# Moving the streamed weight loads from the sync engine's queue to the scalar engine's queue

A Trainium2 kernel in raw Bass, reviewed for correctness before it was run.

## The reference

~~~python
import jax, jax.numpy as jnp
from jax import lax
import numpy as np
D_MODEL = 2048
BATCH = 1
SEQ = 1024
DEPTH = 1
D_MIX = D_MODEL
HEAD_DIM = 64
RWKV_WIDTH = D_MIX // 2
RWKV_HEADS = RWKV_WIDTH // HEAD_DIM
DECAY_LORA = 64
ICLR_LORA = 64
ATTN_WIDTH = D_MIX - RWKV_WIDTH
ATTN_Q_HEADS = ATTN_WIDTH // HEAD_DIM
GQA_GROUP = 8
ATTN_KV_HEADS = ATTN_Q_HEADS // GQA_GROUP
KV_WIDTH = ATTN_KV_HEADS * HEAD_DIM
WINDOW = 128
BLOCK = 128
RMS_EPS = 1e-5
LNX_EPS = 64e-5
NEG_INF = -1e30
RWKV_COLS = 4 * RWKV_WIDTH + DECAY_LORA + ICLR_LORA
ATTN_COLS = 2 * ATTN_WIDTH + 2 * KV_WIDTH
IN_COLS = RWKV_COLS + ATTN_COLS
kernel_name = "hymba_rwkv7_swa_sink_alibi_block"
def rmsnorm(x, gain):
    xf = x.astype(jnp.float32)
    y = xf * lax.rsqrt(jnp.mean(xf * xf, axis=-1, keepdims=True) + RMS_EPS)
    return (y * gain.astype(jnp.float32)).astype(x.dtype)
def token_shift_lerp(p, mu):
    prev = jnp.pad(p[:, :-1], ((0, 0), (1, 0), (0, 0)))
    return p + (prev - p) * mu
def rwkv7_scan(r, decay, k, v, kk, a):
    B, T, H, N = r.shape
    b = kk * a
    xs = tuple(jnp.swapaxes(t, 0, 1) for t in (r, decay, k, v, kk, b))
    def step(S, inp):
        r_t, w_t, k_t, v_t, kk_t, b_t = inp
        sa = -jnp.einsum('bhvk,bhk->bhv', S, kk_t)
        S = S * w_t[:, :, None, :] + sa[..., None] * b_t[:, :, None, :] + v_t[..., None] * k_t[:, :, None, :]
        y = jnp.einsum('bhvk,bhk->bhv', S, r_t)
        return S, y
    S0 = jnp.zeros((B, H, N, N), jnp.float32)
    _, ys = lax.scan(step, S0, xs)
    return jnp.swapaxes(ys, 0, 1)
def rwkv7_group(p, mu, w0, w_up, a0, a_up, k_k, k_a, r_k, lnx_gain, lnx_bias):
    B, T, _ = p.shape
    H, N = RWKV_HEADS, HEAD_DIM
    p = token_shift_lerp(p, mu)
    cuts = [RWKV_WIDTH, 2 * RWKV_WIDTH, 3 * RWKV_WIDTH, 3 * RWKV_WIDTH + DECAY_LORA,
            3 * RWKV_WIDTH + DECAY_LORA + ICLR_LORA]
    r, k, v, wd, ad, g = jnp.split(p, cuts, axis=-1)
    w_log = -jax.nn.softplus(-(w0 + jnp.tanh(wd) @ w_up)) - 0.5
    decay = jnp.exp(-jnp.exp(w_log))
    a = jax.nn.sigmoid(a0 + ad @ a_up)
    kk = (k * k_k).reshape(B, T, H, N)
    kk = kk / jnp.maximum(jnp.linalg.norm(kk, axis=-1, keepdims=True), 1e-12)
    k = k * (1.0 + (a - 1.0) * k_a)
    rh, kh, vh = (t.reshape(B, T, H, N) for t in (r, k, v))
    y = rwkv7_scan(rh, decay.reshape(B, T, H, N), kh, vh, kk, a.reshape(B, T, H, N))
    mean = jnp.mean(y, axis=-1, keepdims=True)
    var = jnp.mean(jnp.square(y - mean), axis=-1, keepdims=True)
    y = ((y - mean) * lax.rsqrt(var + LNX_EPS)).reshape(B, T, RWKV_WIDTH) * lnx_gain + lnx_bias
    bonus = jnp.sum(rh * kh * r_k, axis=-1, keepdims=True) * vh
    y = y + bonus.reshape(B, T, RWKV_WIDTH)
    return y * jax.nn.silu(g)
def alibi_slopes(n_heads):
    h = jnp.arange(1, n_heads + 1, dtype=jnp.float32)
    return jnp.exp2(-8.0 * h / n_heads)
def swa_sink_alibi_group(p, sinks):
    B, T, _ = p.shape
    nb = T // BLOCK
    cuts = [ATTN_WIDTH, ATTN_WIDTH + KV_WIDTH, ATTN_WIDTH + 2 * KV_WIDTH]
    q, k, v, g = jnp.split(p, cuts, axis=-1)
    qb = q.reshape(B, nb, BLOCK, ATTN_KV_HEADS, GQA_GROUP, HEAD_DIM)
    def band(t):
        tb = t.reshape(B, nb, BLOCK, ATTN_KV_HEADS, HEAD_DIM)
        prev = jnp.concatenate([jnp.zeros_like(tb[:, :1]), tb[:, :-1]], axis=1)
        return jnp.concatenate([prev, tb], axis=2)
    kw, vw = band(k), band(v)
    s = jnp.einsum('bnqhgd,bnkhd->bnhgqk', qb, kw) * (HEAD_DIM ** -0.5)
    qi = jnp.arange(BLOCK)[:, None]
    kj = jnp.arange(2 * BLOCK)[None, :]
    dist = BLOCK + qi - kj
    blk = jnp.arange(nb)[:, None, None]
    valid = (dist >= 0) & (dist < WINDOW) & ((blk - 1) * BLOCK + kj[None] >= 0)
    slopes = alibi_slopes(ATTN_Q_HEADS).reshape(ATTN_KV_HEADS, GQA_GROUP)
    s = s - slopes[:, :, None, None] * dist.astype(jnp.float32)
    s = jnp.where(valid[None, :, None, None], s, NEG_INF)
    sink = jnp.broadcast_to(sinks.reshape(ATTN_KV_HEADS, GQA_GROUP)[None, None, :, :, None, None],
                            s.shape[:-1] + (1,))
    prob = jax.nn.softmax(jnp.concatenate([s, sink], axis=-1), axis=-1)[..., :-1]
    o = jnp.einsum('bnhgqk,bnkhd->bnqhgd', prob, vw).reshape(B, T, ATTN_WIDTH)
    return o * jax.nn.silu(g)
def setup_inputs(seed: int = 0) -> dict:
    key = jax.random.key(seed)
    ks = jax.random.split(key, 20)
    f32 = jnp.float32
    L = DEPTH
    x = jax.random.normal(ks[0], (BATCH, SEQ, D_MODEL), f32)
    norm_gain = 1.0 + 0.05 * jax.random.normal(ks[1], (L, D_MODEL), f32)
    w_in = jax.random.normal(ks[2], (L, D_MODEL, IN_COLS), f32) * D_MODEL ** -0.5
    mu_rwkv = jax.random.uniform(ks[3], (L, RWKV_COLS), f32)
    w0 = jax.random.uniform(ks[4], (L, RWKV_WIDTH), f32, minval=-4.0, maxval=1.0)
    w_up = jax.random.normal(ks[5], (L, DECAY_LORA, RWKV_WIDTH), f32) * 0.5 * DECAY_LORA ** -0.5
    a0 = 0.5 * jax.random.normal(ks[6], (L, RWKV_WIDTH), f32)
    a_up = jax.random.normal(ks[7], (L, ICLR_LORA, RWKV_WIDTH), f32) * 0.5 * ICLR_LORA ** -0.5
    k_k = 0.85 + 0.05 * jax.random.normal(ks[8], (L, RWKV_WIDTH), f32)
    k_a = 1.0 + 0.05 * jax.random.normal(ks[9], (L, RWKV_WIDTH), f32)
    r_k = -0.04 + 0.02 * jax.random.normal(ks[10], (L, RWKV_HEADS, HEAD_DIM), f32)
    lnx_gain = 1.0 + 0.05 * jax.random.normal(ks[11], (L, RWKV_WIDTH), f32)
    lnx_bias = 0.01 * jax.random.normal(ks[12], (L, RWKV_WIDTH), f32)
    attn_sinks = 0.5 * jax.random.normal(ks[13], (L, ATTN_Q_HEADS), f32)
    w_out = jax.random.normal(ks[14], (L, D_MIX, D_MODEL), f32) * D_MIX ** -0.5
    final_gain = 1.0 + 0.05 * jax.random.normal(ks[15], (D_MODEL,), f32)
    return {"x": x, "norm_gain": norm_gain, "w_in": w_in, "mu_rwkv": mu_rwkv, "w0": w0,
            "w_up": w_up, "a0": a0, "a_up": a_up, "k_k": k_k, "k_a": k_a, "r_k": r_k,
            "lnx_gain": lnx_gain, "lnx_bias": lnx_bias, "attn_sinks": attn_sinks,
            "w_out": w_out, "final_gain": final_gain}
def reference(x, norm_gain, w_in, mu_rwkv, w0, w_up, a0, a_up, k_k, k_a, r_k,
              lnx_gain, lnx_bias, attn_sinks, w_out, final_gain):
    f32 = jnp.float32
    for l in range(DEPTH):
        h = rmsnorm(x, norm_gain[l])
        proj = (h @ w_in[l]).astype(f32)
        p_rwkv, p_attn = proj[..., :RWKV_COLS], proj[..., RWKV_COLS:]
        y_rwkv = rwkv7_group(p_rwkv, mu_rwkv[l].astype(f32), w0[l].astype(f32),
                             w_up[l].astype(f32), a0[l].astype(f32), a_up[l].astype(f32),
                             k_k[l].astype(f32), k_a[l].astype(f32), r_k[l].astype(f32),
                             lnx_gain[l].astype(f32), lnx_bias[l].astype(f32))
        y_attn = swa_sink_alibi_group(p_attn, attn_sinks[l].astype(f32))
        mix = jnp.concatenate([y_rwkv, y_attn], axis=-1).astype(x.dtype)
        x = x + mix @ w_out[l]
    return rmsnorm(x, final_gain)
_drawn_inputs = setup_inputs
def setup_inputs(seed=0):
    import zlib
    import numpy as np
    out = dict(_drawn_inputs(seed))
    spreads = {}
    factors = {'w_up': 4.345,
     'k_k': 32.098,
     'k_a': 3.496,
     'r_k': 4.218,
     'lnx_gain': 3.563,
     'lnx_bias': 26.272,
     'attn_sinks': 6.888}
    for name, (base, spread) in spreads.items():
        noise = np.random.default_rng([zlib.crc32(name.encode()), seed]).standard_normal(out[name].shape)
        drawn = base * np.exp(spread * noise) if base else spread * noise
        out[name] = __import__('jax').numpy.asarray(drawn.astype(out[name].dtype))
    for name, factor in factors.items():
        out[name] = (out[name] * factor).astype(out[name].dtype)
    return out
~~~

## The kernel before

This version passed the check below.

Parts that the change does not touch are left out, as marked.

~~~python
import math
from contextlib import ExitStack
import concourse.bass as bass
import numpy as np
from concourse import mybir
F32 = mybir.dt.float32
F32R = mybir.dt.float32r
U8 = mybir.dt.uint8
ALU = mybir.AluOpType
ACT = mybir.ActivationFunctionType
AX = mybir.AxisListType.X
P = 128
T = 1024
D = 2048
KC = D // P
HD = 64
PAIRS = 8
HEADS = 2 * PAIRS
LORA = 64
RW = PAIRS * P
AW = PAIRS * P
KVW = 2 * HD
RWKV_COLS = 4 * RW + 2 * LORA
TILES = (RWKV_COLS + 2 * AW + 2 * KVW) // P
C = 64
BT = 128
SUB = 32
SETS = 4
OWN = SUB // SETS
HALF = T // 2
SB = BT // 2
KEYS = BT + SB
NB = HALF // BT
NCH = HALF // C
BH = 2 * NB
QK = KC // 4
DECAY = math.exp(-0.5)
RMS_EPS = 1e-5
LNX_EPS = 64e-5
PRE = 3
PER = 6
SPAN = 4 * PER
INTERVALS = 2 * PAIRS
H1 = PRE + PER * PAIRS
OUT0 = 2 * H1
OUT1 = OUT0 + KC
ROWS = 4 * OUT1
CBS = D // HALF
TBS = HALF // P
PASSES = [(cb, range(TBS)) for cb in range(CBS - 1)] + [(CBS - 1, (0, 1)), (CBS - 1, (2, 3))]
LAST_UNITS = 4
QUARTERS = ROWS + KC * len(PASSES)
PIECES = [(cb, tb) for cb, tbs in PASSES for tb in tbs]
ADDED_AT = [ROWS + KC * (at + 1) + 1 + 2 * i for at, (_, tbs) in enumerate(PASSES[:-1]) for i in range(len(tbs))]
FIRST_SCALED = ADDED_AT[-1] + 1
WIDE, WIDE_RAW = 3 * ((ROWS + KC) // 3 + 1), 6
FIRST = (0, H1, OUT0, OUT1)
RAW, SPLIT, STAGE, SECOND = 3, 5, 5, 3
TAIL = 38
PLACES = 2 * 2 * 2 * (HALF // BT)
EARLY = 8
K_T, V_T, Q_T, GA_T, R_T, G_T = range(6)
PAR = ["mu_r", "mu_k", "mu_v", "mu_g", "w0", "a0", "k_k", "k_a", "r_k", "gain", "bias"]
NPAR = len(PAR)
CONSTS = {}
# ... lines 66 to 70 left out
CONST_COLS = _at
# ... lines 72 to 88 left out
def base(i):
    return 4 * PRE + SPAN * i + (4 * PRE if i >= PAIRS else 0)
def last_of_half(i):
    return i % PAIRS == PAIRS - 1
# ... lines 93 to 96 left out
IN_TURN = tuple(s - 2 for s in FIRST[1:])
START = 4 * PRE
def quarter_at(gq):
    if gq < START:
        part_, s = divmod(gq, PRE)
        return s, part_
    s, part_ = divmod(gq, 4)
    for first in IN_TURN:
        if first <= s < first + 2:
            part_, second = divmod(gq - 4 * first, 2)
            return first + second, part_
    return s, part_
def done(s):
    if s < PRE:
        return START - PRE + s + 1
    return 4 * s + (7 if s in IN_TURN else 4)
def bank_of(s):
    return (6, 7, 4)[s] if s < PRE else s % 2
def values_before(ph):
    return (0, PAIRS - 1, INTERVALS - 1, INTERVALS)[ph]
# ... lines 117 to 126 left out
TURNS = ((0, 0), (1, 1), (0, 1), (1, 0))
def many(ap, n):
    return ap.unsqueeze(1).broadcast_to([ap.shape[0], n, ap.shape[1]])
def program(nc, io, scr):
    with ExitStack() as ctx:
        def sb(name, shape, dt=F32):
            return ctx.enter_context(nc.sbuf_tensor(name, shape, dt))
# ... lines 134 to 136 left out
        def sem(name):
            return ctx.enter_context(nc.semaphore(name))
# ... lines 139 to 143 left out
        x_lo = sb("x_lo", [P, KC, HALF], F32R)
        w_raw = [sb(f"w_raw{i}", [P, QK * P]) for i in range(RAW)]
        w_hi = [sb(f"w_hi{i}", [P, QK * P], F32R) for i in range(SPLIT)]
        w_lo = [sb(f"w_lo{i}", [P, QK * P], F32R) for i in range(SPLIT)]
        own_stage = [sb(f"stage{i}", [P, HALF]) for i in range(3)]
        w_raw += own_stage
        work = sb("work", [P, 8, HALF])
        k, a, s1, sw, grow, r, g, sig = (work[:, i] for i in range(8))
# ... lines 152 to 230 left out
        psum = ctx.enter_context(nc.psum_tensor("psum", [P, 8, HALF], F32))
        par1_landed, consts_landed, par_landed = sem("par1_landed"), sem("consts_landed"), sem("par_landed")
        sinks_landed, fgain_landed = sem("sinks_landed"), sem("fgain_landed")
        ident_landed = sem("ident_landed")
        w_landed = [sem(f"w_landed{i}") for i in range(WIDE_RAW)]
        x_landed = [sem(f"x_landed{i}") for i in range(STAGE)]
        second_landed = [sem(f"second_landed{i}") for i in range(SECOND)]
        second_squared = sem("second_squared")
        up_landed = [sem(f"up_landed{i}") for i in range(2)]
        w_high, w_ready, w_used, tile_read = sem("w_high"), sem("w_ready"), sem("w_used"), sem("tile_read")
        x_high, x_ready, first_squared = sem("x_high"), sem("x_ready"), sem("first_squared")
        first_mean, first_diagonal = sem("first_mean"), sem("first_diagonal")
        first_landed = [sem(f"first_landed{b}") for b in range(NB)]
# ... lines 244 to 276 left out
        c_squared, c_summed, mean_done, c_rooted = (sem("c_squared"), sem("c_summed"), sem("mean_done"),
                                                    sem("c_rooted"))
        scaled, out_stored = sem("scaled"), sem("out_stored")
        row_gain_landed = sem("row_gain_landed")
        row_in_landed = [sem(f"row_in_landed{i}") for i in range(2)]
        row_read, row_squared, row_gained = sem("row_read"), sem("row_squared"), sem("row_gained")
        row_full, row_summed, row_rooted, row_inverted = (sem("row_full"), sem("row_summed"), sem("row_rooted"),
                                                          sem("row_inverted"))
        scaled_by_act, scaled_by_dve = sem("scaled_by_act"), sem("scaled_by_dve")
        steps, pool_steps = sem("steps"), sem("pool_steps")
        inited, pool_inited = sem("inited"), sem("pool_inited")
        apart = sem("apart")
        def raw_of(gq):
            if gq < WIDE:
                return gq % RAW, gq // RAW + 1
            turn_, slot = divmod(gq - WIDE, WIDE_RAW)
            return slot, turn_ + 1 + (WIDE // RAW if slot < RAW else 0)
        def loaded_by(gq):
            return min(QUARTERS - 1, gq + 6 + (WIDE_RAW - RAW if gq + 6 >= WIDE else 0))
        def const(name):
            return cst[:, slice(*CONSTS[name])]
        def p(n, name):
            at = PAR.index(name)
            return par[:, n, at:at + 1]
        def current(gq):
            return [(j, gq - base(j)) for j in range(INTERVALS + 1) if 0 <= gq - base(j) < TAIL]
        def chunk_pair(gq):
            for ph in range(1, 4):
                pair = gq - (4 * FIRST[ph] - 6)
                if 0 <= pair < KC // 2:
                    return ph, 2 * pair, 2
            return None
        with nc.Block() as block:
            @block.sync
            def _(sp):
                def load_w(gq):
                    slot = raw_of(gq)[0]
                    if gq >= WIDE + WIDE_RAW:
                        sp.wait_ge(w_ready, gq - WIDE_RAW + 1)
                    elif slot >= RAW:
                        sp.wait_ge(x_ready, 4 * KC)
                    elif gq >= RAW:
                        sp.wait_ge(w_ready, gq - RAW + 1)
                    if gq < ROWS:
                        s, part_ = quarter_at(gq)
                        src = io["w_in"][s % H1, part_] if s < OUT0 else io["w_out"][s - OUT0, part_]
                    else:
                        at, c = divmod(gq - ROWS, KC)
                        src = io["w_rows"][PASSES[at][0], c]
                    sp.dma_start(w_raw[slot][:], src).then_inc(w_landed[slot], 16)
                def load_x(ph, c):
                    x = 16 * ph + c
                    if x >= STAGE:
                        sp.wait_ge(x_ready, x - STAGE + 1)
                    if ph in (1, 2) and x % STAGE >= 3:
                        sp.wait_ge(kk_read, PAIRS * ph)
                    if ph and x % STAGE < 3:
                        sp.wait_ge(o_full, values_before(ph))
                    if ph == 3:
                        sp.wait_ge(s_full, 2 * INTERVALS)
                    cols = slice((ph % 2) * HALF, (ph % 2 + 1) * HALF)
                    if ph < 2:
                        src = io["x_t"][c, :, cols]
                    else:
                        if c < PAIRS:
                            sp.wait_ge(mix_stored, 16 * (PAIRS * (ph - 2) + c + 1))
                        else:
                            sp.wait_ge(mixa_stored, 16 * (PAIRS * (ph - 2) + c - PAIRS + 1))
                        src = scr["MIX"][c, :, cols]
                    sp.dma_start(stage[ph][x % STAGE], src).then_inc(x_landed[x % STAGE], 16)
                def load_first_rows(b):
                    if b == 3:
                        sp.wait_ge(first_squared, 1)
                    sp.dma_start(first_rows[b], io["x_rows"][b * P:(b + 1) * P]).then_inc(first_landed[b], 16)
                def load_second(c):
                    if c == 0:
                        sp.wait_ge(first_squared, NB)
                    if c >= SECOND:
                        sp.wait_ge(second_squared, c - SECOND + 1)
                    sp.dma_start(second[c % SECOND], io["x_t"][c, :, HALF:]).then_inc(second_landed[c % SECOND], 16)
                def load_up(j):
                    if j >= 2:
                        sp.wait_ge(lora_done, 2 * (j - 2) + 2)
                    sp.dma_start(lora_up[j % 2][:], io["lora_up"][j % PAIRS]).then_inc(up_landed[j % 2], 16)
                def recurrence(i, at):
                    if at == 2:
# ... lines 363 to 392 left out
                    if at == 13:
# ... lines 394 to 396 left out
                        for hh in range(2):
                            for x in range(2):
                                first = HD * hh + SUB * x
                                sp.dma_start(xt[first:first + SUB, :, SUB * x:SUB * (x + 1)], rows[x, hh]
                                             ).then_inc(xt_back, 16)
                    h, n = divmod(i, PAIRS)
                    cols = slice(h * HALF, (h + 1) * HALF)
                    if at == 20:
                        sp.wait_ge(mixa_ready, i + 1)
                        sp.dma_start(scr["MIX"][PAIRS + n, :, cols], sa[:]).then_inc(mixa_stored, 16)
                    if at == 35:
                        sp.wait_ge(mix_ready, i + 1)
                        sp.dma_start(scr["MIX"][n, :, cols], ym[:].rearrange("p m t -> p (m t)")
                                     ).then_inc(mix_stored, 16)
                def residual(u):
                    if u >= 2:
                        sp.wait_ge(tile_read, OUT0 + u - 1)
                    else:
                        sp.wait_ge(rkr_ready, INTERVALS)
                        sp.wait_ge(lora_done, 2 * INTERVALS)
                        sp.wait_ge(exps, INTERVALS)
                    sp.dma_start(x_in[u % 2], io["x_t"][u, :, 0:HALF]).then_inc(xin_landed[u % 2], 16)
                def store(t):
                    sp.wait_ge(scaled, t + 1)
                    sp.dma_start(io["out"][t], xn[0][t]).then_inc(out_stored, 16)
                def residual_rows(n):
                    cb, tb = PIECES[n]
                    if n < 2:
                        sp.wait_ge(tile_read, OUT0 + KC)
                    else:
                        sp.wait_ge(row_read, n - 1)
                    sp.dma_start(x_in[n % 2], io["x_rows"][HALF + tb * P:HALF + (tb + 1) * P, cb * HALF:(cb + 1) * HALF]
                                 ).then_inc(row_in_landed[n % 2], 16)
                def store_rows(tb, cb):
                    if cb < 2:
                        sp.wait_ge(scaled_by_act, 2 * tb + cb + 1)
                    else:
                        sp.wait_ge(scaled_by_dve, 2 * tb + cb - 1)
                    sp.dma_start(io["out_rows"][tb * P:(tb + 1) * P, cb * HALF:(cb + 1) * HALF], row_piece[tb][cb]
                                 ).then_inc(out_stored, 16)
                for part_ in range(4):
                    load_w(PRE * part_)
                    for c in range(4 * part_, 4 * part_ + 4):
                        load_x(0, c)
                    for s in range(1, PRE):
                        load_w(PRE * part_ + s)
                    if part_ < 3:
                        load_first_rows(part_)
                load_first_rows(3)
                load_up(0)
                load_up(1)
                for gq in range(QUARTERS):
                    for ahead in range(loaded_by(gq - 1) + 1, loaded_by(gq) + 1):
                        if ahead >= START:
                            load_w(ahead)
                    if 12 <= gq < 12 + KC:
                        load_second(gq - 12)
                    for j, at in current(gq):
                        if j >= 1:
                            recurrence(j - 1, at)
                        if j + 2 < INTERVALS and at == 3:
                            load_up(j + 2)
                    following = chunk_pair(gq + 1)
                    if following:
                        ph, first, count = following
                        for c in range(first, first + count):
                            load_x(ph, c)
                    u = gq // 4 - OUT0
                    if 0 <= u < KC and gq % 4 == 0:
                        residual(u)
                    if gq == ROWS + 4:
                        sp.wait_ge(x_ready, 4 * KC)
                        sp.dma_start(gain_row, io["gain_row"]).then_inc(row_gain_landed, 16)
                    if gq == ROWS + KC - 4:
                        residual_rows(0)
                        residual_rows(1)
                    if gq - 1 in ADDED_AT:
                        residual_rows(ADDED_AT.index(gq - 1) + 2)
                    if gq >= ROWS + 9 and gq - ROWS - 9 < KC:
                        store(gq - ROWS - 9)
                    if gq >= QUARTERS - 2 * CBS:
                        store_rows(*divmod(gq - (QUARTERS - 2 * CBS), CBS))
                for tb, cb in ((2, 0), (2, 2), (2, 1), (2, 3), (3, 0), (3, 2), (3, 1), (3, 3)):
                    store_rows(tb, cb)
                sp.wait_ge(out_stored, 16 * 2 * KC)
            @block.gpsimd
            def _(pool):
                count = [0]
                def then(ins):
                    ins.then_inc(pool_steps, 1)
# ... lines 487 to 518 left out
                        pool.wait_ge(bonus_read, INTERVALS)
                        then(nc.gpsimd.tensor_copy(c_acc[:], c_sq[u % 2]))
                    else:
                        then(nc.gpsimd.tensor_tensor(c_acc[:], c_acc[:], c_sq[u % 2], ALU.add))
                    pool.sem_inc(c_summed, 1)
                def gain_rows(cb):
                    pool.wait_ge(row_gain_landed, 16)
                    for tb in range(TBS):
                        pool.wait_ge(row_squared, TBS * cb + tb + 1)
                        piece = row_piece[tb][cb]
                        nc.gpsimd.tensor_tensor(piece, piece, gain_row[:, cb * HALF:(cb + 1) * HALF], ALU.mult
                                                ).then_inc(row_gained, 1)
                nc.gpsimd.memset(xt[:], 0.0)
                nc.gpsimd.memset(state[:], 0.0)
                nc.gpsimd.memset(kw[:, :, 0:BT], 0.0)
                nc.gpsimd.memset(vs[:], 0.0)
                then(nc.gpsimd.memset(va[:, 0], 0.0))
                pool.sem_inc(pool_inited, 1)
                for gq in range(QUARTERS):
                    for j, at in current(gq):
                        if j >= 1:
                            if at == 4:
                                inverses(j - 1)
                            if at == 14:
                                clear(j - 1)
                    for u in range(KC):
                        if gq == done(OUT0 + u) + 1:
                            accumulate(u)
                    for at in range(CBS - 1):
                        if gq == ROWS + KC * (at + 1):
                            gain_rows(at)
            @block.scalar
            def _(act):
                def copy(dst, src, scale=1.0):
                    return nc.scalar.activation(dst, src, ACT.Copy, scale=scale)
                def high(gq):
                    slot, times = raw_of(gq)
                    act.wait_ge(w_landed[slot], 16 * times)
                    if gq >= SPLIT:
                        act.wait_ge(w_used, gq - SPLIT + 1)
                    copy(w_hi[gq % SPLIT][:], w_raw[slot][:]).then_inc(w_high, 1)
                def slices(ph, begin, count):
                    if ph:
                        act.wait_ge(w_used, 4 * (FIRST[ph] - 2) + 2 * (begin // 4) + 2)
                    for c in range(begin, begin + count):
                        x = 16 * ph + c
                        act.wait_ge(x_landed[x % STAGE], 16 * (x // STAGE + 1))
                        scale = par1[:, c:c + 1] if ph < 2 else 1.0
                        copy(x_hi[:, c], stage[ph][x % STAGE], scale).then_inc(x_high, 1)
                def square_first(b):
                    act.wait_ge(first_landed[b], 16)
                    nc.scalar.activation(first_rows[b], first_rows[b], ACT.Square, accum_out=first_sums[:, b:b + 1]
                                         ).then_inc(first_squared, 1)
                def square_second(c):
                    act.wait_ge(second_landed[c % SECOND], 16 * (c // SECOND + 1))
                    if c >= 2:
                        act.wait_ge(sq_added, c - 1)
                    nc.scalar.activation(second_sq[c % 2], second[c % SECOND], ACT.Square).then_inc(second_squared, 1)
                def prepare(gq):
                    if gq == START - 3:
                        act.wait_ge(first_mean, 1)
                        nc.scalar.activation(rms[0][:], psum[:, 2], ACT.Sqrt, bias=eps[:, 0:1]).then_inc(rooted, 1)
                    if gq == 32:
                        act.wait_ge(ms_done, 1)
                        nc.scalar.activation(rms[1][:], psum[:, 4], ACT.Sqrt, bias=eps[:, 0:1]).then_inc(rooted, 1)
                    if 14 <= gq < 14 + KC:
                        square_second(gq - 14)
                    if gq in (START, 4 * H1 + 6):
                        h = gq // (4 * H1)
                        act.wait_ge(lora_ready, 2 * h + 1)
                        nc.scalar.activation(lora[0:LORA], lora[0:LORA], ACT.Tanh).then_inc(lora_ready, 1)
                    if gq in (base(0) + 5, base(PAIRS) + 5):
                        h = gq // (4 * H1)
                        act.wait_ge(va_full, h + 1)
                        copy(va[:, 1 + NB * h:1 + NB * (h + 1)].rearrange("p b d -> p (b d)"), psum[:, 3]
# ... lines 594 to 630 left out
                def turned_p(i, rnd):
                    act.wait_ge(pt_full, 2 * i + rnd + 1)
                    if rnd == 0:
                        act.wait_ge(o_full, i)
                        act.wait_ge(x_ready, KC * slices_before(i))
                    copy(turned[rnd][0], psum[:, 6, 0:2 * KEYS])
                    copy(turned[rnd][1], psum[:, 7, 0:2 * KEYS]).then_inc(pt_read, 1)
# ... lines 638 to 694 left out
                def square(u):
                    act.wait_ge(tile_read, OUT0 + u + 1)
                    if u >= 2:
                        act.wait_ge(c_summed, u - 1)
# ... lines 699 to 709 left out
                    nc.scalar.activation(c_sq[n % 2], row_piece[tb][cb], ACT.Square,
                                         accum_out=row_sums[:, tb, cb:cb + 1]).then_inc(row_squared, 1)
                def root_rows(tb):
                    act.wait_ge(row_summed, tb + 1)
                    nc.scalar.activation(row_inv[:, tb:tb + 1], row_inv[:, tb:tb + 1], ACT.Sqrt, bias=eps[:, 0:1],
                                         scale=1.0 / D).then_inc(row_rooted, 1)
                def scale_rows(tb):
                    act.wait_ge(row_inverted, tb + 1)
                    act.wait_ge(row_gained, TBS * (CBS - 1))
                    for cb in range(2):
                        copy(row_piece[tb][cb], row_piece[tb][cb], row_inv[:, tb:tb + 1]).then_inc(scaled_by_act, 1)
                nc.scalar.dma_start(par1[:], io["par1"]).then_inc(par1_landed, 16)
                act.wait_ge(inited, 1)
                copy(part[:, 0:2], eps[:])
                for part_ in range(4):
                    high(PRE * part_)
                    if part_ == 0:
                        act.wait_ge(par1_landed, 16)
                    slices(0, 4 * part_, 4)
                    for s in range(1, PRE):
                        high(PRE * part_ + s)
                    if part_ == 0:
                        nc.scalar.dma_start(cst[:], io["consts"]).then_inc(consts_landed, 16)
                        nc.scalar.dma_start(par[:], io["par"]).then_inc(par_landed, 16)
                        nc.scalar.dma_start(sinks[:], io["sinks"]).then_inc(sinks_landed, 16)
                        nc.scalar.dma_start(fgain[:], io["final_gain"]).then_inc(fgain_landed, 16)
                        nc.scalar.dma_start(sub_ident[:], io["sub_ident"]).then_inc(ident_landed, 16)
                    else:
                        square_first(part_ - 1)
                square_first(3)
                act.wait_ge(fgain_landed, 16)
                for gq in range(QUARTERS):
                    for j, at in current(gq):
                        if j >= 1 and 21 <= at < 25:
                            chain(j - 1, 2 * (at - 21) + 1)
                    if START <= gq + 4 < QUARTERS:
                        high(gq + 4)
                    for j, at in current(gq):
                        if j >= 1 and 20 <= at < 24:
                            chain(j - 1, 2 * (at - 20))
                        if j >= 1 and at == 18:
                            values_by_chunk(j - 1)
                    pair = chunk_pair(gq)
                    if pair:
                        slices(*pair)
                    prepare(gq)
                    for j, at in current(gq):
                        if j >= 1:
                            recurrence(j - 1, at)
                        if j < INTERVALS:
                            channels(j, at)
                    for u in range(KC):
                        if gq == done(OUT0 + u) + 1:
                            square(u)
                    if gq == ROWS + 5:
                        root()
                    if gq in ADDED_AT:
                        square_rows(ADDED_AT.index(gq))
                    if gq == FIRST_SCALED:
                        root_rows(0)
                        root_rows(1)
                    if gq - FIRST_SCALED in (1, 2):
                        scale_rows(gq - FIRST_SCALED - 1)
                for tb in (2, 3):
                    square_rows(PIECES.index((CBS - 1, tb)))
                    root_rows(tb)
                    scale_rows(tb)
            @block.vector
            def _(dve):
                count = [0]
                def then(ins):
# ... lines 781 to 783 left out
                def low(gq):
                    dve.wait_ge(w_high, gq + 1)
                    nc.vector.tensor_tensor(w_lo[gq % SPLIT][:], w_raw[raw_of(gq)[0]][:], w_hi[gq % SPLIT][:].bitcast(F32),
                                            ALU.subtract).then_inc(w_ready, 1)
                def slices(ph, begin, count):
                    for c in range(begin, begin + count):
                        x = 16 * ph + c
                        dve.wait_ge(x_high, x + 1)
                        src, hi = stage[ph][x % STAGE], x_hi[:, c].bitcast(F32)
                        if ph < 2:
                            ins = nc.vector.scalar_tensor_tensor(x_lo[:, c], src, par1[:, c:c + 1], hi,
                                                                 ALU.mult, ALU.subtract)
                        else:
                            ins = nc.vector.tensor_tensor(x_lo[:, c], src, hi, ALU.subtract)
                        ins.then_inc(x_ready, 1)
                def read_tile(s, dst, scale=None):
                    dve.wait_ge(w_used, done(s))
                    if scale is None:
                        then(nc.vector.tensor_tensor(dst, psum[:, bank_of(s)], rms[s // H1][:], ALU.mult))
                    else:
                        then(nc.vector.scalar_tensor_tensor(dst, psum[:, bank_of(s)], scale, rms[s // H1][:],
                                                            ALU.mult, ALU.mult))
                    dve.sem_inc(tile_read, 1)
# ... lines 807 to 818 left out
                def prepare(gq):
                    h, at = divmod(gq, 4 * H1)
                    if h > 1:
                        return
                    s = h * H1
                    if 14 <= gq < 14 + KC:
                        c = gq - 14
# ... lines 826 to 831 left out
                    if gq == 36:
                        dve.wait_ge(rooted, 2)
                        then(nc.vector.reciprocal(rms[1][:], rms[1][:]))
                    if gq == START - 4:
                        dve.wait_ge(first_squared, NB)
                        nc.vector.tensor_tensor(first_spread[:].rearrange("p (b t) -> p b t", b=NB),
                                                many(const("ident"), NB),
                                                first_sums.unsqueeze(2).broadcast_to([P, NB, P]), ALU.mult
                                                ).then_inc(first_diagonal, 1)
                    if gq == START - 3:
                        dve.wait_ge(rooted, 1)
                        then(nc.vector.reciprocal(rms[0][:], rms[0][:]))
                    if at == (5 if h else START - 1):
                        shifted(s, h, 4 * PAIRS, lora[:], par1[:, KC:KC + 1])
                        dve.sem_inc(lora_ready, 1)
                    if at == (8 if h else START):
                        dve.wait_ge(w_used, done(s + 1))
                        if h == 0:
                            dve.wait_ge(pool_inited, 1)
                        cols = slice(BT + h * HALF, BT + (h + 1) * HALF)
                        for kv in range(2):
                            src = slice(kv * HD, (kv + 1) * HD)
                            for half in range(2):
                                then(nc.vector.tensor_tensor(kw[half * HD:(half + 1) * HD, kv, cols],
                                                             psum[src, bank_of(s + 1)], rms[h][src], ALU.mult))
                        dve.sem_inc(tile_read, 1)
                    if at == (12 if h else START + 1):
                        read_tile(s + 2, raw[:, 1:HALF + 1])
                        dve.sem_inc(va_raw, 1)
                def channels(j, at):
                    h, n = divmod(j, PAIRS)
                    chunks = "p (b c t) -> p b c t"
                    if at == 3:
# ... lines 865 to 957 left out
                def softmax_scores(i, rnd):
                    h, n = divmod(i, PAIRS)
                    dve.wait_ge(s_full, 2 * i + rnd + 1)
                    if rnd:
# ... lines 962 to 991 left out
                def between_blocks(i):
                    h, n = divmod(i, PAIRS)
                    kv = slice((n // 4) * HD, (n // 4 + 1) * HD)
                    if n == 0:
# ... lines 996 to 1097 left out
                def add(u):
                    dve.wait_ge(w_used, done(OUT0 + u))
                    dve.wait_ge(xin_landed[u % 2], 16 * (u // 2 + 1))
                    nc.vector.tensor_tensor(xn[0][u], psum[:, bank_of(OUT0 + u)], x_in[u % 2], ALU.add
                                            ).then_inc(tile_read, 1)
                def invert():
# ... lines 1104 to 1140 left out
                for part_ in range(4):
                    low(PRE * part_)
                    if part_ == 0:
                        dve.wait_ge(par1_landed, 16)
                    slices(0, 4 * part_, 4)
                    for s in range(1, PRE):
                        low(PRE * part_ + s)
                dve.wait_ge(consts_landed, 16)
                dve.wait_ge(par_landed, 16)
# ... lines 1150 to 1152 left out
                for gq in range(QUARTERS):
                    for j, at in current(gq):
                        if j >= 1 and at == 8:
                            softmax_norm(j - 1, 0)
                        if j >= 1 and at == 16:
                            level(j - 1, 0)
                    if START <= gq + 4 < QUARTERS:
                        low(gq + 4)
                    for j, at in current(gq):
# ... lines 1162 to 1179 left out
                    for u in range(KC):
                        if gq == done(OUT0 + u):
                            add(u)
                    if gq == ROWS + 7:
                        dve.wait_ge(fgain_landed, 16)
                        invert()
                    if 0 <= gq - ROWS - 8 < KC:
                        scale(gq - ROWS - 8)
                    if gq in ADDED_AT:
                        dve.wait_ge(w_used, ROWS + KC * ((gq - ROWS) // KC))
                        add_rows(ADDED_AT.index(gq))
                    if gq == FIRST_SCALED:
# ... lines 1192 to 1209 left out
            def _(pe):
                def turn(dst, src):
                    return nc.tensor.transpose(dst, src, const("ident"))
                def quarter(gq, between):
                    s, part_ = quarter_at(gq)
                    if part_ == 0 and s >= PRE + 2:
                        pe.wait_ge(tile_read, s - 1)
                    pe.wait_ge(w_ready, gq + 1)
                    for kk in range(QK):
                        c = QK * part_ + kk
                        if s in FIRST:
                            pe.wait_ge(x_ready, 16 * FIRST.index(s) + c + 1)
                        if kk == 2:
                            between()
# ... lines 1224 to 1299 left out
                def scores(i, rnd):
                    h, n = divmod(i, PAIRS)
                    if rnd == 0:
                        pe.wait_ge(t_read, 3 * i + 2)
# ... lines 1304 to 1328 left out
                def values(i):
                    h, n = divmod(i, PAIRS)
                    kv = slice((n // 4) * HD, (n // 4 + 1) * HD)
                    pe.wait_ge(pt_read, 2 * i + 2)
# ... lines 1333 to 1483 left out
                def rows(gq):
                    at, c = divmod(gq - ROWS, KC)
                    cb, tbs = PASSES[at]
                    if gq == ROWS:
                        pe.wait_ge(yt_read, INTERVALS)
                        pe.wait_ge(y_read, INTERVALS)
                        pe.wait_ge(h_read, INTERVALS)
                        pe.wait_ge(state_new, NCH * INTERVALS)
                    if at == 0:
                        pe.wait_ge(x_ready, 3 * KC + c + 1)
                    if at == 1 and c == 0:
                        pe.wait_ge(tile_read, OUT0 + KC)
                        pe.wait_ge(c_rooted, 1)
                    if at in (2, 3) and c == 0:
                        pe.wait_ge(row_read, TBS * (at - 1))
                    pe.wait_ge(w_ready, gq + 1)
                    for tb in tbs:
                        mm = row_products(gq, tb, c, cb)
                    mm.then_inc(w_used, 1)
                def last_rows():
                    cb, tbs = PASSES[-1]
                    pe.wait_ge(w_ready, QUARTERS)
                    for tb in tbs:
                        for n in range(LAST_UNITS, 0, -1):
                            mm = row_products(QUARTERS - n, tb, KC - n, cb)
                        mm.then_inc(row_full, 1)
                for gq in range(QUARTERS - LAST_UNITS):
                    for j, at in current(gq):
                        if j >= 1:
                            recurrence(j - 1, at)
                        if j < INTERVALS:
                            channels(j, at)
                    if gq == START:
                        pe.wait_ge(consts_landed, 16)
                        pe.wait_ge(first_diagonal, 1)
                        nc.tensor.matmul(psum[:, 2], const("mean"), first_spread[:], start=True, stop=True
                                         ).then_inc(first_mean, 1)
                    if gq == 31:
                        pe.wait_ge(sq_added, KC)
                        nc.tensor.matmul(psum[:, 4], const("mean"), sq_sum, start=True, stop=True).then_inc(ms_done, 1)
                    if gq == ROWS + 4:
                        pe.wait_ge(c_summed, KC)
                        nc.tensor.matmul(psum[:, 2], const("mean"), c_acc[:], start=True, stop=True
                                         ).then_inc(mean_done, 1)
                    def between():
                        for j, at in current(gq):
                            if j >= 1 and 20 <= at < 24:
                                chain(j - 1, 2 * (at - 20))
                    if gq < ROWS:
                        quarter(gq, between)
                    else:
                        rows(gq)
                last_rows()
SCRATCH = {
# ... lines 1538 to 1540 left out
def layout(inputs):
# ... lines 1542 to 1560 left out
    out = {
        "x_t": x_t,
        "w_in": tiles(a["w_in"][0], starts),
        "w_out": tiles(a["w_out"][0], range(0, D, P)),
        "par": par,
        "par1": np.concatenate([channels(a["norm_gain"][0], KC), mu[3 * RW:3 * RW + 2 * LORA, None]], axis=1),
        "w_rows": a["w_out"][0].reshape(KC, P, CBS, HALF).transpose(2, 0, 1, 3),
        "x_rows": a["x"][0],
        "gain_row": np.broadcast_to(a["final_gain"], (P, D)),
# ... lines 1570 to 1576 left out
def kernel(**inputs):
# ... lines 1578 to 1581 left out
    io = {name: nc.dram_tensor(f"in_{name}", arrays[f"in_{name}"].shape, F32, kind="ExternalInput").ap()
          for name in (n[3:] for n in arrays)}
    scr = {name: nc.dram_tensor(f"scratch_{name}", shape, F32).ap() for name, shape in SCRATCH.items()}
    io["out"] = nc.dram_tensor("out", (KC, P, HALF), F32, kind="ExternalOutput").ap()
    io["out_rows"] = nc.dram_tensor("out_rows", (HALF, D), F32, kind="ExternalOutput").ap()
    program(nc, io, scr)
    r = run_bass_kernel_spmd(nc, [arrays], core_ids=[0])
    first = np.asarray(r.results[0]["out"]).reshape(D, HALF).T
    return np.concatenate([first, np.asarray(r.results[0]["out_rows"]).reshape(HALF, D)])[None]
~~~

## The change

Weight quarters after the first twelve are now issued by the scalar engine, which also splits them, so the sync engine's stream keeps activations, residuals, recurrence traffic and stores. The first twelve quarters stay on sync as `load_first_w`, interleaved with the first x slices. Inside the scalar loop each iteration issues the loads that `loaded_by` calls for just before `high(gq + 4)`, with the same buffer rotation and the same `w_ready` / `x_ready` guards. A weight load should then no longer queue behind unrelated waits on sync.

~~~diff
--- before.py
+++ after.py
@@ -308,23 +308,13 @@
             return None
         with nc.Block() as block:
             @block.sync
             def _(sp):
-                def load_w(gq):
-                    slot = raw_of(gq)[0]
-                    if gq >= WIDE + WIDE_RAW:
-                        sp.wait_ge(w_ready, gq - WIDE_RAW + 1)
-                    elif slot >= RAW:
-                        sp.wait_ge(x_ready, 4 * KC)
-                    elif gq >= RAW:
+                def load_first_w(gq):
+                    if gq >= RAW:
                         sp.wait_ge(w_ready, gq - RAW + 1)
-                    if gq < ROWS:
-                        s, part_ = quarter_at(gq)
-                        src = io["w_in"][s % H1, part_] if s < OUT0 else io["w_out"][s - OUT0, part_]
-                    else:
-                        at, c = divmod(gq - ROWS, KC)
-                        src = io["w_rows"][PASSES[at][0], c]
-                    sp.dma_start(w_raw[slot][:], src).then_inc(w_landed[slot], 16)
+                    s, part_ = quarter_at(gq)
+                    sp.dma_start(w_raw[gq % RAW][:], io["w_in"][s, part_]).then_inc(w_landed[gq % RAW], 16)
                 def load_x(ph, c):
                     x = 16 * ph + c
                     if x >= STAGE:
                         sp.wait_ge(x_ready, x - STAGE + 1)
@@ -434,22 +424,19 @@
                         sp.wait_ge(scaled_by_dve, 2 * tb + cb - 1)
                     sp.dma_start(io["out_rows"][tb * P:(tb + 1) * P, cb * HALF:(cb + 1) * HALF], row_piece[tb][cb]
                                  ).then_inc(out_stored, 16)
                 for part_ in range(4):
-                    load_w(PRE * part_)
+                    load_first_w(PRE * part_)
                     for c in range(4 * part_, 4 * part_ + 4):
                         load_x(0, c)
                     for s in range(1, PRE):
-                        load_w(PRE * part_ + s)
+                        load_first_w(PRE * part_ + s)
                     if part_ < 3:
                         load_first_rows(part_)
                 load_first_rows(3)
                 load_up(0)
                 load_up(1)
                 for gq in range(QUARTERS):
-                    for ahead in range(loaded_by(gq - 1) + 1, loaded_by(gq) + 1):
-                        if ahead >= START:
-                            load_w(ahead)
                     if 12 <= gq < 12 + KC:
                         load_second(gq - 12)
                     for j, at in current(gq):
                         if j >= 1:
@@ -550,8 +537,23 @@
             @block.scalar
             def _(act):
                 def copy(dst, src, scale=1.0):
                     return nc.scalar.activation(dst, src, ACT.Copy, scale=scale)
+                def load_w(gq):
+                    slot = raw_of(gq)[0]
+                    if gq >= WIDE + WIDE_RAW:
+                        act.wait_ge(w_ready, gq - WIDE_RAW + 1)
+                    elif slot >= RAW:
+                        act.wait_ge(x_ready, 4 * KC)
+                    else:
+                        act.wait_ge(w_ready, gq - RAW + 1)
+                    if gq < ROWS:
+                        s, part_ = quarter_at(gq)
+                        src = io["w_in"][s % H1, part_] if s < OUT0 else io["w_out"][s - OUT0, part_]
+                    else:
+                        at, c = divmod(gq - ROWS, KC)
+                        src = io["w_rows"][PASSES[at][0], c]
+                    nc.scalar.dma_start(w_raw[slot][:], src).then_inc(w_landed[slot], 16)
                 def high(gq):
                     slot, times = raw_of(gq)
                     act.wait_ge(w_landed[slot], 16 * times)
                     if gq >= SPLIT:
@@ -741,8 +743,11 @@
                 for gq in range(QUARTERS):
                     for j, at in current(gq):
                         if j >= 1 and 21 <= at < 25:
                             chain(j - 1, 2 * (at - 21) + 1)
+                    for ahead in range(loaded_by(gq - 1) + 1, loaded_by(gq) + 1):
+                        if ahead >= START:
+                            load_w(ahead)
                     if START <= gq + 4 < QUARTERS:
                         high(gq + 4)
                     for j, at in current(gq):
                         if j >= 1 and 20 <= at < 24:
~~~

## The check

The check is the build for the chip, then a run in the instruction-level simulator with its race detector on. The run must end, and the outputs must be finite and agree with the reference within bounds. The ways it can end:

A. it passes
B. a data race: two accesses to the same memory (SBUF, PSUM or DRAM) that nothing orders, a PSUM bank conflict among them
C. a semaphore race: a wait that different increments can meet, or an increment or clear that is not ordered with a wait and can change what the wait sees
D. deadlock or hang: instructions wait on each other for ever, whether the build finds the cycle, the simulator stops, or the run times out
E. NaN or inf turns up in an output or on the way
F. wrong values: finite, but they differ from the reference by more than the check allows
G. a read of memory that was never written or still holds another tile's data, or an access out of bounds
H. the build refuses the kernel: no space, an operand or instruction that the hardware rules do not allow, or a check of the builder such as low-precision accumulation
I. the chip stops the program with an error

## The review, before the run

**Structure.** The slots, the sources and the `w_landed` counts are unchanged. What changes is the stream that executes the waits. SP only issued DMAs, so a wait on `w_ready` there could stay open until DVE caught up. ACT is itself a producer for `w_ready`: `high` increments `w_high`, `low` waits `dve.wait_ge(w_high, gq + 1)`, and only `low` in the code shown increments `w_ready`. Every wait in the moved `load_w` must therefore be satisfiable by `high` calls that precede it in ACT's program.

**Hand-over from SP to ACT.** `PRE = 3` and `START = 12`. Twelve `high` and `low` calls run in the preambles. ACT's first load is quarter 12 at `gq = 6`, waiting `w_ready >= 10`. Quarter 13 waits for 11 and quarter 14 waits for 12. All are met by the preamble. Dropping the `gq >= RAW` test is safe because `ahead >= 12`.

**`w_landed` with two issuing queues.** Load 12 uses slot 0. `w_ready >= 10` means `low(9)` ran, which needed `high(9)`, which waited for 64 on that slot. SP's increments are complete before ACT's start, so no semaphore race.

**Slot reuse.** The wait for `low(gq - 3)` covers both readers of the slot, ACT's copy and DVE's subtract. The extra slots 3 to 5 are `own_stage`. Their wait `x_ready >= 64` follows the phase 3 slices, which end at iteration 473. It carries SP's earlier `o_full` and `s_full` waits transitively. No overwrite is seen.

**Steady state, narrow ring.** Iteration `gq` loads `gq + 6` and waits `w_ready >= gq + 4`, meaning `low(gq + 3)`. Its `high(gq + 3)` was issued in ACT iteration `gq - 1`. That closes with exactly one iteration of slack.

**Change to the wide ring.** Numbers:
- `H1 = 51`, `OUT0 = 102`, `OUT1 = 118`, `ROWS = 472`.
- `WIDE = 3 * (488 // 3 + 1) = 489`, `WIDE_RAW = 6`, `QUARTERS = 552`.
- `loaded_by(482) = 488`, because 488 is below `WIDE`.
- `loaded_by(483) = 483 + 6 + 3 = 492`.

Iteration 483 therefore issues four loads: 489, 490, 491 and 492. All of them come before `high(gq + 4)`, which is `high(487)`.
- Load 489 has slot 0 and waits `w_ready >= 487`. `low(486)` follows `high(486)` from ACT iteration 482, so this passes.
- Load 490 has slot 1. It is below `WIDE + WIDE_RAW = 495` and its slot is below `RAW`, so it takes the `else` branch: `act.wait_ge(w_ready, gq - RAW + 1)`, value 488.
- The 488th increment is `low(487)`, which needs `w_high >= 488`, which is `high(487)`. ACT issues that only after this wait.

ACT waits for DVE, and DVE waits for ACT. Load 491 would need 489, that is `high(488)` from the next iteration. On SP the same burst was harmless, because ACT went on to issue `high(487)` and `high(488)` by itself. Nothing shown raises `w_ready` any other way. PE then stalls at `pe.wait_ge(w_ready, gq + 1)` for quarter 487, and SP stalls on later stores.

After the switch the steady wait would again be `gq + 9 - 6 + 1 = gq + 4`. Only the switching iteration is broken, but execution cannot pass it.

**Other suspicions.** SP no longer gets incidental pacing from `w_ready`. The transfers shown keep their own guards: `x_ready` and `kk_read` in `load_x`, `tile_read` and `row_read` for residuals, `scaled` for stores. The omitted recurrence DMAs cannot be fully closed from this text. Before the switch, ACT's added dependence on DVE reaches only as far as `low(gq + 3)` in iteration `gq - 1`. ACT already depended on PE quarter `gq - 1` through `w_used`. Arithmetic, shapes and layouts are untouched.

**Least trusted place.** The burst of four loads at `gq = 483`, placed ahead of `high(487)` in the same in-order stream.

Chances: A 3%, B 3%, C 1%, D 91%, E 0.5%, F 0.5%, G 0.5%, H 0.4%, I 0.1%.

Forecast: D

## The result

The version deadlocked.

~~~text
DeadlockException: Deadlock detected!
simulate(): machine quiescent with 45 timeline(s) still parked — deadlock:
  core 0 I-12909: parked on SemWait { wait: SyncWait { sync_type: semaphore, id: 123, ant_name: Some("w_high"), wait_mode: sem_ge_imm, wait_value: Some(488), wait_reg: None }, receive_overhead_ns: 7 }
  core 0 I-12910: parked on DeviceAcquire { device: Engine { engine: DVE, component: WAIT_STAGE }, role: OTHER, parts: DeviceParts { mask: 65535, mode: 0 } }
  core 0 I-12912: parked on DeviceAcquire { device: Engine { engine: DVE, component: WAIT_STAGE }, role: OTHER, parts: DeviceParts { mask: 65535, mode: 0 } }
  core 0 I-12913: parked on DeviceAcquire { device: Engine { engine: DVE, component: WAIT_STAGE }, role: OTHER, parts: DeviceParts { mask: 65535, mode: 0 } }
  core 0 I-12915: parked on DeviceAcquire { device: Engine { engine: DVE, component: WAIT_STAGE }, role: OTHER, parts: DeviceParts { mask: 65535, mode: 0 } }
  core 0 I-12916: parked on DeviceAcquire { device: Engine { engine: DVE, component: WAIT_STAGE }, role: OTHER, parts: DeviceParts { mask: 65535, mode: 0 } }
  core 0 I-12918: parked on DeviceAcquire { device: Engine { engine: DVE, component: WAIT_STAGE }, role: OTHER, parts: DeviceParts { mask: 65535, mode: 0 } }
  core 0 I-12919: parked on DeviceAcquire { device: Engine { engine: DVE, component: WAIT_STAGE }, role: OTHER, parts: DeviceParts { mask: 65535, mode: 0 } }
  core 0 I-12921: parked on DeviceAcquire { device: Engine { engine: DVE, component: WAIT_STAGE }, role: OTHER, parts: DeviceParts { mask: 65535, mode: 0 } }
  core 0 I-12927: parked on DeviceAcquire { device: Engine { engine: DVE, component: ISSUE_QUEUE }, role: OTHER, parts: DeviceParts { mask: 65535, mode: 0 } }
  core 0 I-24768: parked on DeviceAcquire { device: Engine { engine: PE, component: WAIT_STAGE }, role: OTHER, parts: DeviceParts { mask: 65535, mode: 0 } }
  core 0 I-24768: parked on SemWait { wait: SyncWait { sync_type: semaphore, id: 124, ant_name: Some("w_ready"), wait_mode: sem_ge_imm, wait_value: Some(488), wait_reg: None }, receive_overhead_ns: 29 }
  core 0 I-24769: parked on DeviceAcquire { device: Engine { engine: PE, component: WAIT_STAGE }, role: OTHER, parts: DeviceParts { mask: 65535, mode: 0 } }
  core 0 I-24770: parked on DeviceAcquire { device: Engine { engine: PE, component: WAIT_STAGE }, role: OTHER, parts: DeviceParts { mask: 65535, mode: 0 } }
  core 0 I-24771: parked on DeviceAcquire { device: Engine { engine: PE, component: WAIT_STAGE }, role: OTHER, part
~~~

## The repair

A later version passed the same check. Against the failing version:

~~~diff
--- before.py
+++ after.py
@@ -286,19 +286,19 @@
         steps, pool_steps = sem("steps"), sem("pool_steps")
         inited, pool_inited = sem("inited"), sem("pool_inited")
         apart = sem("apart")
         def raw_of(gq):
             if gq < WIDE:
                 return gq % RAW, gq // RAW + 1
             turn_, slot = divmod(gq - WIDE, WIDE_RAW)
             return slot, turn_ + 1 + (WIDE // RAW if slot < RAW else 0)
         def loaded_by(gq):
-            return min(QUARTERS - 1, gq + 6 + (WIDE_RAW - RAW if gq + 6 >= WIDE else 0))
+            return min(QUARTERS - 1, gq + 6 + (WIDE_RAW - RAW if gq + 6 >= WIDE + RAW - 1 else 0))
         def const(name):
             return cst[:, slice(*CONSTS[name])]
         def p(n, name):
             at = PAR.index(name)
             return par[:, n, at:at + 1]
         def current(gq):
             return [(j, gq - base(j)) for j in range(INTERVALS + 1) if 0 <= gq - base(j) < TAIL]
         def chunk_pair(gq):
             for ph in range(1, 4):
~~~

## Why

The change moved the weight-load waits after the first twelve quarters from SP's stream into ACT's, but kept the schedule in `loaded_by`. ACT is a link in the chain that satisfies those waits.

**The chain.** In the ACT loop the moved lines stand before the split of the same iteration:

- `for ahead in range(loaded_by(gq - 1) + 1, loaded_by(gq) + 1):` with `load_w(ahead)`
- then `high(gq + 4)`, which increments `w_high`

On DVE, `low` waits `dve.wait_ge(w_high, gq + 1)` and then increments `w_ready`. From iteration 8 on (before that the twelve preamble splits suffice), in iteration `gq`, before its own `high`, ACT has issued splits up to `high(gq + 3)`. So `w_ready` can reach `gq + 4` and no more. Any load in that iteration that asks for more can never be met.

**Narrow ring.** Load `gq + 6` waits `gq + 6 - RAW + 1 = gq + 4`, which is exactly the limit from iteration 8 until the ring widens.

**The jump.** `WIDE` is 489 and `WIDE_RAW - RAW` is 3. `loaded_by(482)` is 488. `loaded_by(483)` is 483 + 6 + 3 = 492, so iteration 483 issues loads 489 to 492. The limit there is 487.

- Load 489 is in slot 0 and asks for 487. It can pass.
- Load 490 is in slot 1. It is below 495 and its slot is below `RAW`, so it takes `act.wait_ge(w_ready, gq - RAW + 1)` with value 488.

In code order ACT stands at load 490 in iteration 483. `high(487)` is later in the same iteration. DVE's `low(487)` waits `w_high >= 488`, which is that `high(487)`. ACT's wait needs the increment of `low(487)`. ACT waits for DVE and DVE waits for ACT.

**The tool message.** I-12909 is parked on `w_high` with `wait_value: Some(488)`, which is `low(487)`. The DVE entries behind it wait for the engine's wait stage and issue queue. The entry I-24768 asks `w_ready` for 488, printed beside PE's wait stage. That fits `pe.wait_ge(w_ready, gq + 1)` for quarter 487. The list breaks off, and no entry in the printed part names ACT.

On SP the same burst passed. SP could park on load 490 while ACT went on to `high(487)` and `high(488)`.

**The repair.** One expression changes: `gq + 6 >= WIDE` becomes `gq + 6 >= WIDE + RAW - 1`, that is 491. The extra three loads move from iteration 483 to iteration 485.

- Iteration 483 issues load 489, asking for 487 against a limit of 487.
- Iteration 484 issues load 490, asking for 488 against 488.
- Iteration 485 issues loads 491 to 494. Load 491 asks for 489 against 489. Loads 492 to 494 are in slots 3 to 5 and wait only for `x_ready >= 64`. The last phase 3 slices come at iteration 473.
- Iteration 486 issues load 495, asking for 495 - 6 + 1 = 490 against 490.

From there the steady wait is again `gq + 4`. The three narrow slots are taken over one per iteration, and the jump falls on the loads that need no new split. This cures the cycle. It drops no wait, and the loads stay on ACT. No other line changes.

**Not settled.** Which wait held ACT is deduced, since its entry is not printed. Placing the loads after `high(gq + 4)` would raise the limit to `gq + 5`, but load 491 in iteration 483 asks for 489 against 488. That move alone would not suffice (not run).

## On a chip

The chip would hang as well, since the cycle lies in the semaphore program and not in a checker's rule. The Trainium skill's DMA page, "DMA: Bandwidth & Descriptors", says a DMA's semaphore wait is held on the issuing sequencer, so load 490's wait holds ACT's stream before `high(487)`. "Debugging Trainium Hangs" in the Trainium skill lists unsatisfiable semaphore waits among the causes of a hang.

## The review in hindsight

The review was right in letter and in place. The deciding step was its opening rule that every wait in the moved `load_w` must be satisfiable by `high` calls earlier in ACT's own program. It then did not stop at the steady state. It computed `loaded_by(482) = 488` and `loaded_by(483) = 492`, took the loads one by one, and found load 490 asking for 488 ahead of `high(487)`. The tool's `w_high` wait for 488 on DVE and the `w_ready` wait for 488 match its account.

It also judged correctly that "Only the switching iteration is broken", which the one-expression repair bears out.

One phrase is loose. For the narrow ring it says "That closes with exactly one iteration of slack." The split needed, `high(gq + 3)`, is the last one ACT has issued at that point, so there is no slack: a wait larger by one would already deadlock. Its expectation that SP stalls on later stores is not visible in the part of the message that is printed.

## What to carry to other kernels

When a load is moved to another engine's stream, its waits come with it. Check whether the new engine takes part, even through another engine, in producing what it now waits for.
Write the largest semaphore value that can be reached at that point of the new stream as a formula in the trip number, and compare it with every wait there.
Do this separately for trips where the prefetch distance or ring size changes, since a wait that just holds in the steady state can fail in a burst.
